# A change to a kernel

A Trainium2 kernel in raw Bass. Each change is traced through the code before it is run; then its result is given, and at the end why.

## The inputs

From the reference program:

~~~python
D_MODEL = 1024
BATCH = 1
SEQ = 512
DEPTH = 2
N_META = 16
GRID_W = 64
EPS = 1e-6
MLA_HEADS = D_MODEL // 128
MLA_NOPE = 64
MLA_ROPE = 32
MLA_V = 64
MLA_Q_RANK = D_MODEL // 4
MLA_KV_RANK = D_MODEL // 8
ROPE_THETA = 10000.0
Q_BLOCK = 128
NAT_HEADS = D_MODEL // 128
NAT_DIM = 64
WIN_ROWS = 8
WIN_COLS = 16
HY_WIDTH = D_MODEL // 2
HY_ORDER = 2
HY_SHORT = 3
HY_BANDS = 16
HY_EMB = 1 + 2 * HY_BANDS
HY_FFN = 64
HY_DIRS = 2
HY_TARGET = 1e-2
HY_MIN_RATE = math.log(1.0 / HY_TARGET) / 1.5
HY_MAX_RATE = math.log(1.0 / HY_TARGET) / 0.3
CF_WIDTH = D_MODEL // 2
CF_KERNEL = 31
MOE_GROUPS = 4
MOE_EXPERTS = 8
MOE_TOPK = 2
MOE_HIDDEN = D_MODEL // 4
A_IN_SIZES = (MLA_Q_RANK, MLA_KV_RANK, MLA_ROPE, NAT_HEADS * NAT_DIM, NAT_HEADS * NAT_DIM, NAT_HEADS * NAT_DIM)
A_OUT_WIDTH = MLA_HEADS * MLA_V + NAT_HEADS * NAT_DIM
C_IN_WIDTH = (HY_ORDER + 1) * HY_WIDTH + 2 * CF_WIDTH
C_OUT_WIDTH = HY_WIDTH + CF_WIDTH
~~~

The reference program's inputs, by name, type and shape:

~~~text
x: float32 [1, 512, 1024]
meta_tokens: float32 [16, 1024]
norm_mix: float32 [2, 1024]
norm_ffn: float32 [2, 1024]
norm_final: float32 [1024]
a_w_in: float32 [1, 1024, 1952]
mla_q_norm: float32 [1, 256]
mla_w_uq: float32 [1, 256, 768]
mla_kv_norm: float32 [1, 128]
mla_w_ukv: float32 [1, 128, 1024]
nat_rpb: float32 [1, 8, 15, 31]
a_w_out: float32 [1, 1024, 1024]
c_w_in: float32 [1, 1024, 2560]
hy_short_w: float32 [1, 3, 1536]
hy_short_b: float32 [1, 1536]
hy_ffn_w1: float32 [1, 33, 64]
hy_ffn_b1: float32 [1, 64]
hy_ffn_w2: float32 [1, 64, 64]
hy_ffn_b2: float32 [1, 64]
hy_ffn_w3: float32 [1, 64, 2048]
hy_sin_freq: float32 [1, 64]
hy_log_decay: float32 [1, 2, 2, 512]
hy_bias: float32 [1, 2, 512]
cf_dw_w: float32 [1, 31, 512]
cf_dw_b: float32 [1, 512]
cf_ln_g: float32 [1, 512]
cf_ln_b: float32 [1, 512]
c_w_out: float32 [1, 1024, 1024]
moe_w_group: float32 [2, 1024, 4]
moe_b_group: float32 [2, 4]
moe_w_router: float32 [2, 4, 1024, 8]
moe_b_router: float32 [2, 4, 8]
moe_w1: float32 [2, 4, 8, 1024, 256]
moe_w3: float32 [2, 4, 8, 1024, 256]
moe_w2: float32 [2, 4, 8, 256, 1024]
~~~

## The kernel

This version passes the check below. Parts that the changes do not touch are left out, as marked.

~~~python
import math
from contextlib import ExitStack
import numpy as np
import concourse.bass as bass
from concourse import mybir
F32 = mybir.dt.float32
I32 = mybir.dt.int32
ALU = mybir.AluOpType
ACT = mybir.ActivationFunctionType
AX = mybir.AxisListType
P = 128
D = 1024
KC = D // P
META = 16
SEQ = 512
T = META + SEQ
HT = T // 2
NT = 5
EPS = 1e-6
HEADS = 8
NOPE, ROPE, VD = 64, 32, 64
QK = NOPE + ROPE
QR, KVR = 256, 128
WIN_ROWS, WIN_COLS, GRID_W = 8, 16, 64
GROUPS, EXPERTS, HID = 4, 8, 256
NE = GROUPS * EXPERTS
NL = GROUPS + NE
# ... lines 28 to 30 left out
NX = (2 * T - 1) // CAP
SLOTS = (NE + NX) * CAP
HYW = 512
HYC = HYW // P
# ... lines 35 to 39 left out
FC = 5
FL = T // 2 + 1
FT = 3
# ... lines 43 to 46 left out
def rows_of(t):
    return P if t < 4 else META
# ... lines 49 to 52 left out
def time_cols(t):
    return slice(META + P * t, META + P * t + P) if t < 4 else slice(0, META)
def tile_cols(t):
    return slice(P * t, P * t + rows_of(t))
class Chain:
    def __init__(self, sem):
        self.sem, self.n = sem, 0
    def link(self, eng, ins):
        self.n += 1
        ins.then_inc(self.sem, 1)
        eng.wait_ge(self.sem, self.n)
def build(nc, A):
# ... lines 65 to 72 left out
    def clear(*sems):
        for s in sems:
# ... lines 75 to 79 left out
    with top:
        sb = scope_alloc(top)
        ps = top.enter_context(nc.psum_tensor("ps", [P, 8, 512], F32))
# ... lines 83 to 94 left out
        s_router = sem("router_loaded")
        router_loads = ((router_b, "router_b"), (later, "later"), (valid, "valid"), (first, "first"),
                        (expert_tab, "expert_tab"))
        dve_chain, act_chain = Chain(sem("dve_chain")), Chain(sem("act_chain"))
# ... lines 99 to 106 left out
        def load_gain(sp, gbc, gain):
            sp.dma_start(gbc[:, :], gain).then_inc(s_gain, 16)
# ... lines 109 to 114 left out
        with nc.Block() as block:
            @block.sync
            def _(sp):
                for t in range(NT):
                    sp.dma_start(h[0:rows_of(t), t, :], A["x"][0, P * t:P * t + P, :] if t < 4 else A["meta_tokens"]).then_inc(s_in[t], 16)
                load_gain(sp, gain0, A["norm_mix0"])
                sp.dma_start(ident[:, :], A["ident"]).then_inc(s_ident, 16)
                for dst, name in router_loads:
                    src = A[name]
                    sp.dma_start(dst[:, :] if len(src.shape) == 2 else dst[:, :, :], src).then_inc(s_router, 16)
# ... lines 125 to 135 left out
                dve.wait_ge(s_one, 2)
        def clear_slots(eng):
            rows = [xs[n:n + P, :] for n in range(0, SLOTS, P)] + [ys[n:n + P, :] for n in range(NE * CAP, SLOTS, P)]
# ... lines 139 to 145 stand in the diff
                al = scope_alloc(scope)
                ms, rt, rs = (al(f"{tag}_{n}", [P, NT]) for n in ("ms", "rt", "rs"))
                with nc.Block() as block:
                    @block.sync
                    def _(sp):
                        for dst, src, done in also:
                            sp.dma_start(dst, src).then_inc(done, 16)
                        if store is not None:
                            s_out = sem("output_stored")
                            for t in range(tiles):
                                sp.wait_ge(s_xn, t + 1)
                                sp.dma_start(store[0, P * t:P * t + P, :], xn[:, t, :]).then_inc(s_out, 16)
                            sp.wait_ge(s_out, 16 * tiles)
                    @block.scalar
                    def _(act):
                        act.wait_ge(s_ms, 1)
                        act.activation(rt[:, :], ms[:, :], ACT.Sqrt).then_inc(s_rt, 1)
                        if yT is not None:
                            for t in range(NT):
                                act.wait_ge(s_tp, 2 * t + 1)
                                act.copy(yT[:, 0:4, time_cols(t)],
                                         ps[:, (2 * t) % 8, :].rearrange("p (c n) -> p c n", c=4)[:, :, 0:rows_of(t)]
                                         ).then_inc(s_ea, 1)
                    @block.vector
                    def _(dve):
                        dve.wait_ge(s_squares, tiles)
                        dve.tensor_scalar(ms[:, :], ssq[:, :], 1.0 / D, EPS, ALU.mult, ALU.add).then_inc(s_ms, 1)
                        dve.wait_ge(s_rt, 1)
                        dve_chain.link(dve, dve.reciprocal(rs[:, :], rt[:, :]))
                        dve.wait_ge(s_gain, 16)
                        for t in range(NT if yT is not None else tiles):
                            r = rows_of(t)
                            dve.scalar_tensor_tensor(out=xn[0:r, t, :], in0=h[0:r, t, :], scalar=rs[0:r, t:t + 1],
                                                     in1=gbc[0:r, :], op0=ALU.mult, op1=ALU.mult).then_inc(s_xn, 1)
                        if yT is not None:
                            for t in range(NT):
                                dve.wait_ge(s_tp, 2 * t + 2)
                                dve.tensor_copy(yT[:, 4:8, time_cols(t)],
                                                ps[:, (2 * t + 1) % 8, :].rearrange("p (c n) -> p c n", c=4)[:, :, 0:rows_of(t)]
                                                ).then_inc(s_ed, 1)
                        else:
                            dve.wait_ge(s_xn, tiles)
                    @block.tensor
                    def _(pe):
                        if yT is None:
                            return
                        for t in range(NT):
                            r = rows_of(t)
                            pe.wait_ge(s_xn, t + 1)
                            xc = xn[0:r, t, :].rearrange("p (q c) -> p c q", c=KC)
                            for half in range(2):
                                if t == 4:
                                    pe.wait_ge(s_ed if half else s_ea, 1)
                                bank = (2 * t + half) % 8
# ... lines 200 to 205 stand in the diff
                sp.dma_start(wo[:, k, :], w[k * P:(k + 1) * P, :]).then_inc(s_wo, 16)
        def out_phase(tag, chunk, wo, s_wo, cols, tiles, prefetch, scratch):
            s_job, s_add = sem_again("out_product"), sem_again("out_added")
            with nc.Block() as block:
# ... lines 210 to 213 left out
                def _(pe):
                    pe.wait_ge(s_wo, 16 * KC)
                    for j in range(2 * tiles):
# ... lines 217 to 219 left out
                        for k in range(KC):
                            last = pe.matmul(ps[0:rows_of(t), j % 8, :], chunk(k)[:, cols(t)], wo[:, k, n * 512:(n + 1) * 512],
                                             start=k == 0, stop=k == KC - 1)
                        last.then_inc(s_job, 1)
                @block.vector
                def _(dve):
                    for j in range(2 * tiles):
                        t, n = divmod(j, 2)
                        r = rows_of(t)
# ... lines 229 to 231 left out
                    dve.wait_ge(s_add, 2 * tiles)
# ... lines 233 to 242 left out
        def expert_weights(L, ring_scope):
# ... lines 244 to 246 left out
            def ral(name, shape):
                return ring_scope.enter_context(nc.sbuf_tensor(f"m{L}_{name}", shape, F32, side="right"))
            w1, w3, w2 = ral("w1", [P, RING, KC, HID]), ral("w3", [P, RING, KC, HID]), ral("w2", [P, RING, 2, D])
# ... lines 250 to 256 left out
            gbc, scratch = ral("gain", [P, D]), ral("squares", [P, D])
            def prefetch(sp):
                load_gain(sp, gbc, A[f"norm_ffn{L}"])
# ... lines 260 to 262 left out
            return w1, w3, w2, s_w13, s_w2, load_w13, load_w2, gbc, scratch, prefetch
        def moe_phase(L, weights, ring_scope, tiles, ahead, gain):
            tag = f"m{L}_"
            def sems(*names):
                return [sem_again("moe_" + n) for n in names]
            with ExitStack() as moe:
                al = scope_alloc(moe)
                gate = al(tag + "gate", [P, 2, NT])
                posi = al(tag + "posi", [P, 2, NT], I32)
                xe = al(tag + "extra", [1, NX + 1], I32)
                with ExitStack() as scope:
                    al = scope_alloc(scope)
# ... lines 275 to 289 stand in the diff
            m4, oh4, g4, ohv = (al(tag + n, [P, NT, 4]) for n in ("m4", "oh4", "g4", "oh4_valid"))
            el, e2, eq = al(tag + "el", [P, NT, 8]), al(tag + "e2", [P, NT, 8]), al(tag + "eq", [P, NT, 8])
# ... lines 292 to 297 left out
            nt, ntb, cnt = al(tag + "nt", [NE, 1]), al(tag + "ntb", [NE, P]), al(tag + "count", [NE, 1])
            bcol, bend, ind, ind2 = al(tag + "bcol", [NE, 1]), al(tag + "bend", [NE, 1]), al(tag + "ind", [NE, NX]), al(tag + "ind2", [NE, NX])
            s_lg, s_ga, s_ex, s_M, s_cum, s_nt, s_base, s_ind, s_xe = sems(
                "logits", "differences", "exps", "choices", "ranks", "tiles", "bases", "extras", "extra_experts")
# ... lines 302 to 306 left out
            row = lambda ap, n: ap.unsqueeze(1).to_broadcast([P, NT, n])
            NB = (T - 1) // CAP
# ... lines 309 to 320 stand in the diff
                            pe.matmul(ps[:, 5, t * NE:(t + 1) * NE], ones[:, :], M[:, k, :], start=k == 0, stop=False)
                        pe.matmul(ps[:, 5, t * NE:(t + 1) * NE], later[:, :], M[:, t, :], start=t == 0, stop=True)
# ... lines 323 to 338 left out
                def _(dve):
                    def do(ins):
                        dve_chain.link(dve, ins)
# ... lines 342 to 345 left out
                    def both(*ins):
                        for i in ins:
                            i.then_inc(dve_chain.sem, 1)
                        dve_chain.n += len(ins)
                        dve.wait_ge(dve_chain.sem, dve_chain.n)
# ... lines 351 to 359 stand in the diff
                    tt(oh4[:, :, :], G, wide(col(GM), 4), ALU.is_equal)
                    tt(oh4[:, :, :], oh4[:, :, :], row(first[:, 0:4], 4), ALU.mult)
# ... lines 362 to 365 left out
                    both(dve.tensor_tensor(by_group(M[:, :, :]), by_group(Lg[:, :, GROUPS:NL]), each(oh4[:, :, :]), ALU.mult),
# ... lines 367 to 381 left out
                    both(*(dve.tensor_tensor(by_group(OH[:, k, :, :]), oh[:, k, :, :].unsqueeze(2).to_broadcast([P, NT, GROUPS, EXPERTS]),
# ... lines 383 to 421 left out
        def scatter_phase(tag, xn, posi, tiles):
            s_sc = sem(tag + "rows_scattered")
            with nc.Block() as block:
                @block.gpsimd
                def _(pool):
                    for t in range(tiles):
                        for k in range(2):
                            r = rows_of(t)
                            pool.indirect_dma_start(xs[:, :], bass.IndirectOffsetOnAxis(posi[0:r, k, t:t + 1], 0),
                                                    xn[0:r, t, :], None).then_inc(s_sc, 16)
                    pool.wait_ge(s_sc, 2 * tiles * 16)
        def expert_phase(tag, sems, weights, xe):
            w1, w3, w2, s_w13, s_w2, load_w13, load_w2 = weights[0:7]
            with ExitStack() as scope:
# ... lines 436 to 441 left out
                s_x = sems(*(f"x_{r}" for r in range(RING)))
                s_yo = sems("y_out_0", "y_out_1")
                s_tx, s_txc, s_ab, s_sg, s_hd, s_th, s_thc, s_y, s_yd = sems(
                    "x_turned", "xT_copied", "hidden_products", "silu_done", "hidden_ready", "hidden_turned", "hT_copied",
                    "y_product", "y_copied")
                s_ew, s_ex, s_eo = sems("extra_weights", "extra_x", "extra_y_out")
                s_turning, = sems("turning")
# ... lines 449 to 491 left out
                def silu(act, e, bank):
                    act.wait_ge(s_ab, e + 1)
                    act.activation(sg[UP, :], ps[C, bank, 0:HID], ACT.Silu).then_inc(s_sg, 1)
# ... lines 495 to 498 left out
                def hide(dve, e, bank):
                    dve.wait_ge(s_sg, e + 1)
                    dve.tensor_tensor(hd[:, :], sg[UP, :], ps[UP, bank, 0:HID], ALU.mult).then_inc(s_hd, 1)
# ... lines 502 to 673 left out
        with ExitStack() as last:
          al = scope_alloc(last)
          mT = al("mT", [P, KC, T])
          with ExitStack() as attn:
# ... lines 678 to 684 left out
            with ExitStack() as scope:
                al = scope_alloc(scope)
                yT = al("yT_a", [P, KC, T])
                R = 4
                s_w = [sem_again(f"projection_w{j}_loaded") for j in range(R)]
                wr = al("a1_w", [P, R, KC, P])
                with ExitStack() as s2:
                    xn = scope_alloc(s2)("xn_a", [P, NT, D])
# ... lines 693 to 700 left out
                s_wnv, s_job, s_ea, s_ed = sem("a1_wnv_loaded"), sem("a1_product"), sem("a1_act_copied"), sem("a1_dve_copied")
# ... lines 702 to 879 left out
            with ExitStack() as scope:
# ... lines 881 to 894 left out
                MLA_SCALE, NAT_SCALE = QK ** -0.5, NOPE ** -0.5
# ... lines 896 to 907 left out
                with nc.Block() as block:
# ... lines 909 to 916 left out
                    def _(pe):
                        for n in range(STEPS + PVLAG + NT):
# ... lines 919 to 935 left out
                            if m >= 0 and m % (2 * NT) == NT and m // NT < NH:
# ... lines 937 to 942 left out
                                for k in range(2):
                                    for kc in range(NT):
                                        for i in range(2):
                                            at = (g + i) % HEADS * VD
# ... lines 947 to 963 left out
                    def _(dve):
                        for n in range(STEPS + LAG):
                            if n < STEPS:
# ... lines 967 to 973 left out
                                if g >= HEADS and t == 0:
                                    dve.wait_ge(s_bias, HEADS)
                                    dve.wait_ge(s_tr, NT * (g - 1))
                                    if g < HEADS + 2:
                                        dve.memset(Pb[0:META, g % 2, 4, META:T], 0.0).then_inc(s_cl, 1)
# ... lines 979 to 983 left out
                                else:
                                    row = prob(n)
                                    if t < 4:
                                        bias = tb[:, g - HEADS, :, :].rearrange("p a b -> p (a b)")
                                        at = (6 - 2 * t) * GRID_W
                                        dve.scalar_tensor_tensor(
                                            out=row[:, META:T], in0=ps[0:r, 2 * s, :], scalar=NAT_SCALE,
                                            in1=bias[:, at:at + SEQ], op0=ALU.mult, op1=ALU.add).then_inc(dve_chain.sem, 1)
# ... lines 992 to 1008 left out
                    def _(act):
                        for n in range(STEPS + PVLAG + NT):
                            if NT * HEADS <= n - LAG < STEPS:
                                copy_turned(act, act.copy, n - LAG)
                            if n < STEPS:
# ... lines 1014 to 1018 left out
                                if g < HEADS:
                                    if t == 0 and g >= 2:
                                        act.wait_ge(s_tr, NT * (g - 1))
                                    act.activation(halves(prob(n)), pair(n % 2, slice(0, r)), ACT.Exp, bias=ng[0:r, b:b + 1],
                                                   scale=MLA_SCALE, accum_out=sm[0:r, b:b + 1]).then_inc(s_ex, 1)
# ... lines 1024 to 1044 left out
          weights = expert_weights(0, ring)
# ... lines 1046 to 1048 left out
        with ExitStack() as conv:
# ... lines 1050 to 1055 left out
            dft = al("dft", [P, 2, FT, FC * P])
            idft = al("idft", [P, 2 * FC, FL])
# ... lines 1058 to 1061 left out
            ntc = al("neg_time", [P, 2, FT])
            ck = al("ck", [P, FC])
# ... lines 1064 to 1067 left out
            with ExitStack() as scope:
                al = scope_alloc(scope)
                yT = al("yT_c", [P, KC, T])
                R = 6
                s_w = [sem_again(f"projection_w{j}_loaded") for j in range(R)]
                wr = al("c1_w", [P, R, KC, P])
                with ExitStack() as s2:
                    xn = scope_alloc(s2)("xn_c", [P, NT, D])
                    norm_phase("nrm2", gain, xn, yT, also=[(wr[:, j, :, :], A["wc"][j], s_w[j]) for j in range(R)])
                ahead.close()
# ... lines 1078 to 1084 stand in the diff
                cw = al("cf_w", [P, HYC, CFK])
                cb = al("cf_b", [P, HYC])
                s_dw = sem("c1_depthwise")
# ... lines 1088 to 1092 left out
                small = [(feat[:, :], "feat"), (w1[:, :], "hy_ffn_w1"), (w2[:, :], "hy_ffn_w2"), (vec[:, :], "hy_vec"),
                         (w3[0:HY_FFN, :, :], "hy_ffn_w3"), (eld[:, :, :], "log_decay"), (ntc[:, :, :], "neg_time"),
                         (ck[:, :], "ck"), (hb[:, :, :], "hy_bias")]
# ... lines 1096 to 1103 left out
                s_taps, s_pad, s_job, s_ea, s_ed, s_cv = (sem(f"c1_{n}") for n in (
                    "taps_loaded", "pads_set", "product", "act_copied", "gated", "short_done"))
                with nc.Block() as block:
                    @block.sync
                    def _(sp):
                        sp.dma_start(sw[:, :, :], A["short_w"]).then_inc(s_taps, 16)
                        sp.dma_start(sbias[:, :], A["short_b"]).then_inc(s_taps, 16)
                        sp.dma_start(cw[:, :, :], A["cf_w"]).then_inc(s_taps, 16)
                        sp.dma_start(cb[:, :], A["cf_b"]).then_inc(s_taps, 16)
                        for j in range(NJ):
                            if j >= R:
                                sp.wait_ge(s_job, j - R + 1)
                                sp.dma_start(wr[:, j % R, :, :], A["wc"][j]).then_inc(s_w[j % R], 16)
                            if j == 0:
                                for dst, name in small:
                                    sp.dma_start(dst, A[name]).then_inc(s_ld, 16)
                        sp.dma_start(dft[:, :, :, :], A["dft"]).then_inc(s_tables, 16)
                        sp.dma_start(idft[:, :, :], A["idft"]).then_inc(s_tables, 16)
                    @block.tensor
                    def _(pe):
                        for j in range(NJ):
# ... lines 1125 to 1131 stand in the diff
                                pe.wait_ge(s_ld, LD)
                                for n in range(2):
                                    last = pe.matmul(ps[HF, 6 + n, 0:FL], w1[:, :], feat[:, n * FL:(n + 1) * FL],
# ... lines 1135 to 1138 left out
                            elif j == 6:
                                pe.wait_ge(s_sin, 1)
                                pe.wait_ge(s_ed, 2)
# ... lines 1142 to 1147 left out
                            for n in range(2):
                                for c in range(KC):
                                    last = pe.matmul(ps[:, 2 * s + n, 0:HT], wr[:, j % R, c, :],
                                                     yT[:, c, n * HT:(n + 1) * HT], start=c == 0, stop=c == KC - 1)
                            last.then_inc(s_job, 1)
# ... lines 1153 to 1158 stand in the diff
                                act.activation(hid[HF, :, :], arg[:, :, :], ACT.Sin).then_inc(s_sin, 1)
                            if i == 3:
                                act.wait_ge(s_ld, LD)
# ... lines 1162 to 1164 left out
                            if i >= 2:
                                act.wait_ge(s_ed, i - 1)
                            act.activation(halves(sg[:, i % 2, :]), pair((2 * i) % 4), ACT.Sigmoid).then_inc(s_ea, 1)
                        for j in range(NHY):
                            act.wait_ge(s_job, NG + j + 1)
# ... lines 1170 to 1175 stand in the diff
                        def depthwise(count):
                            nonlocal taps
                            for n in range(taps, min(taps + count, CFK * HYC)):
# ... lines 1179 to 1183 left out
                                else:
                                    dve.wait_ge(s_dw, n - 1)
                                    ins = dve.scalar_tensor_tensor(out=cc[:, c, :], in0=x, scalar=cw[:, c, k:k + 1],
# ... lines 1187 to 1189 left out
                        def affine(k):
# ... lines 1191 to 1193 left out
                            dve_chain.link(dve, dve.tensor_scalar(arg[:, :, :], ps[HF, 6:8, 0:FL], vec[:, k:k + 1], vec[:, 2:3],
                                                                  ALU.add, ALU.mult))
                            dve_chain.link(dve, dve.tensor_scalar(kk[:, :, :], arg[:, :, :], 1.0 / (2 * math.pi), MAGIC, ALU.mult, ALU.add))
                            dve_chain.link(dve, dve.tensor_scalar(kk[:, :, :], kk[:, :, :], MAGIC, None, ALU.subtract))
                            for part in TURN:
                                dve_chain.link(dve, dve.scalar_tensor_tensor(out=arg[:, :, :], in0=kk[:, :, :], scalar=-part, in1=arg[:, :, :],
                                                                             op0=ALU.mult, op1=ALU.add))
                            dve.tensor_scalar(arg[:, :, :], arg[:, :, :], PI_IN, -PI_IN, ALU.min, ALU.max).then_inc(s_arg, 1)
                        dve_chain.link(dve, dve.memset(glu[:, :, :], 0.0))
                        dve_chain.link(dve, dve.memset(w3[HY_FFN:P, :, :], 0.0))
                        dve_chain.link(dve, dve.memset(hid[HY_FFN:P, :, :], 0.0))
                        dve.memset(xp[:, :, :], 0.0).then_inc(s_pad, 1)
                        dve.wait_ge(s_taps, 64)
                        dve.wait_ge(s_ld, LD)
                        affine(0)
                        for i in range(HYC):
                            dve.wait_ge(s_ea, i + 1)
                            dve.wait_ge(s_job, 2 * i + 2)
                            dve.tensor_tensor(halves(glu[:, i, PAD31:PAD31 + T]), pair((2 * i + 1) % 4), halves(sg[:, i % 2, :]),
                                              ALU.mult).then_inc(s_ed, 1)
                            dve.wait_ge(s_ed, i + 1)
                            if i == 1:
                                depthwise(20)
                            if i == 2:
# ... lines 1218 to 1232 stand in the diff
                            if j < NHY - 1:
                                depthwise(8)
                        depthwise(CFK * HYC)
                        dve.wait_ge(s_dw, CFK * HYC)
            with ExitStack() as scope:
                al = scope_alloc(scope)
                CD = al("CD", [P, 2 * FC, HYW])
                FS = al("FS", [P, 4 * FT, HYW])
                product = al("product", [P, 2 * FC, HYW])
                zt = al("zt", [P, 2, FT, HYW])
# ... lines 1243 to 1245 left out
                s_f, s_dec, s_fe, s_fs = (sem(f"c2_{n}") for n in ("filter_product", "decay", "filter_decayed", "filter_ready"))
                s_tp, s_zt, s_sp, s_se, s_ab, s_cx, s_iv, s_z = (sem(f"c2_{n}") for n in (
                    "z_turned", "z_copied", "spectrum", "spectrum_copied", "z_spectrum", "product_ready", "inverse", "z_ready"))
                s_zero, s_uv = sem("c2_padding_zero"), sem("c2_filter_sums")
                with nc.Block() as block:
                    def filters(pe, o, t):
                        n, r = FT * o + t, fold_rows(t)
                        if n:
                            pe.wait_ge(s_fe, n)
                        if o:
                            pe.wait_ge(s_cx, FC)
# ... lines 1257 to 1261 left out
                    def turn_z(pe, o):
                        pe.wait_ge(s_zf, HYC * (o + 1))
                        for i in range(2 * FT):
                            t, g = divmod(i, 2)
                            r = fold_rows(t)
                            if i >= 2:
                                pe.wait_ge(s_zt, 2 * FT * o + i - 1)
                            if o:
                                pe.wait_ge(s_z, HYC)
# ... lines 1271 to 1280 stand in the diff
                                pe.wait_ge(s_se, 2 * FC * o + i - 1)
# ... lines 1282 to 1299 stand in the diff
                                pe.wait_ge(s_cx, FC * o + m - 1)
                            for g in range(2):
                                for t in range(FT):
                                    last = pe.matmul(ps[0:r, 2 * (m % 2) + g, :], dft[:, g, t, m * P:m * P + r], zt[:, g, t, :],
# ... lines 1304 to 1315 stand in the diff
                    @block.tensor
                    def _(pe):
                        filters(pe, 0, 0)
                        turn_z(pe, 0)
                        for t in range(1, FT):
# ... lines 1321 to 1325 left out
                        for c in range(HYC):
                            if c < FT:
# ... lines 1328 to 1334 left out
                    def decays(act, o):
                        for t in range(FT):
                            r = fold_rows(t)
                            if FT * o + t >= 1:
                                act.wait_ge(s_fe, FT * o + t)
                            for v in range(2):
                                act.activation(dec[0:r, v, :, :], eld[0:r, o::2, :], ACT.Exp,
                                               scale=ntc[0:r, v, t:t + 1]).then_inc(s_dec, 1)
                    def copy_zt(act, o):
                        for i in range(2 * FT):
                            t, g = divmod(i, 2)
                            r = fold_rows(t)
                            act.wait_ge(s_tp, 2 * FT * o + i + 1)
                            if t == FT - 1:
                                act.wait_ge(s_zero, 1)
                            act.copy(zt[0:r, g, t, :], ps[0:r, 4 + g, :]).then_inc(s_zt, 1)
                    def scale_spectrum(act, o):
# ... lines 1352 to 1358 stand in the diff
                        for v in range(2):
                            act.activation(dec[0:r, v, :, :], eld[0:r, 0::2, :], ACT.Exp,
                                           scale=ntc[0:r, v, 0:1]).then_inc(s_dec, 1)
                        copy_zt(act, 0)
                        for t in range(1, FT):
                            r = fold_rows(t)
                            act.wait_ge(s_fe, t)
                            for v in range(2):
                                act.activation(dec[0:r, v, :, :], eld[0:r, 0::2, :], ACT.Exp,
                                               scale=ntc[0:r, v, t:t + 1]).then_inc(s_dec, 1)
                        scale_spectrum(act, 0)
                        decays(act, 1)
                        act.wait_ge(s_cx, FC)
# ... lines 1372 to 1374 left out
                    def _(pool):
                        pool.memset(zt[:, :, FT - 1, :], 0.0).then_inc(s_zero, 1)
                        pool.memset(product[:, 2 * (FC - 1):2 * FC, :], 0.0).then_inc(s_zero, 1)
                        for n in range(2 * FT):
                            r, t = fold_rows(n % FT), n % FT
                            if n == FT:
                                pool.wait_ge(s_sp, 2 * FC)
                            pool.wait_ge(s_uv, 2 * n + 2)
                            pool.tensor_tensor(FS[0:r, 4 * t:4 * t + 2, :], uv[0:r, 0, :, :], uv[0:r, 1, :, :], ALU.add).then_inc(s_fs, 1)
                    def fold_filters(dve, o, t):
# ... lines 1385 to 1391 left out
                        if o:
                            dve.wait_ge(s_cx, FC)
                            if t:
                                dve.wait_ge(s_z, t)
                        fil = tm[:, :, :].rearrange("p (v d) c -> p v d c", v=2)
                        dve.tensor_tensor(tm[0:r, :, :], ps[0:r, 0:4, :], dec[0:r, :, :, :].rearrange("p v d c -> p (v d) c"),
                                          ALU.mult).then_inc(s_fe, 1)
                        dve.wait_ge(s_fe, n + 1)
# ... lines 1400 to 1407 left out
                    def multiply_spectra(dve, o):
                        dve.wait_ge(s_uv, 2 * FT * (o + 1))
                        dve.wait_ge(s_zero, 2)
                        if o:
                            dve.wait_ge(s_z, HYC)
                        for m in range(FC):
                            bank = 2 * (m % 2)
                            r = spectrum_rows(m)
                            dve.wait_ge(s_ab, FC * o + m + 1)
                            dve.wait_ge(s_se, 2 * FC * o + 2 * m + 2)
                            if FC * o + m:
                                dve.wait_ge(s_cx, FC * o + m)
# ... lines 1420 to 1424 left out
                            for k, (at, odd) in enumerate(rows):
                                dve_chain.link(dve, dve.tensor_tensor(product[at, 2 * m + odd, :], tm[at, 0, :], tm[at, 1, :], ALU.subtract))
                                op = dve.tensor_tensor(product[at, 2 * m + 1 - odd, :], tm[at, 2, :], tm[at, 3, :], ALU.add)
                                if k == len(rows) - 1:
                                    op.then_inc(s_cx, 1)
                                else:
                                    dve_chain.link(dve, op)
                    def unfold(dve, o, c):
                        dve.wait_ge(s_iv, HYC * o + c + 1)
                        dve.wait_ge(s_cx, FC * (o + 1))
                        if not o:
                            dve.wait_ge(s_uv, 2 * (FT + min(c + 1, FT)))
                        if HYC * o + c:
                            dve.wait_ge(s_z, HYC * o + c)
                        bank = 4 + 2 * (c % 2)
                        t1 = tm[:, 2 * (c % 2):2 * (c % 2) + 2, :].rearrange("p a b -> p (a b)")[:, 0:T]
                        parts = ((slice(0, FL), slice(0, FL), ALU.add), (slice(FL, T), slice(FL - 2, 0, -1), ALU.subtract))
                        for at, mirror, op in parts:
                            ins = dve.scalar_tensor_tensor(out=t1[:, at], in0=hy[:, c, at], scalar=hb[:, o, c:c + 1],
                                                           in1=ps[:, bank, mirror], op0=ALU.mult, op1=ALU.add)
                        dve_chain.link(dve, ins)
                        for at, mirror, op in parts:
                            ins = dve.tensor_tensor(t1[:, at], t1[:, at], ps[:, bank + 1, mirror], op)
                        dve_chain.link(dve, ins)
                        dve.tensor_tensor(hy[:, c, :], t1, gates[:, HYC * o + c, :], ALU.mult).then_inc(s_z, 1)
                    @block.vector
                    def _(dve):
# ... lines 1452 to 1455 left out
                        for c in range(HYC):
# ... lines 1457 to 1459 left out
                            dve.wait_ge(s_z, c + 1)
# ... lines 1461 to 1465 left out
            with ExitStack() as scope:
# ... lines 1467 to 1475 left out
                weights = expert_weights(1, ring)
                JOBS = 2 * (NT - 1)
                with nc.Block() as block:
                    @block.sync
                    def _(sp):
                        for k in range(KC):
                            sp.dma_start(wo[:, k, :], A["c_w_out"][k * P:(k + 1) * P, :]).then_inc(s_wz if k < HYC else s_wc, 16)
                        sp.dma_start(lg[:, :, :], A["ln_gb"]).then_inc(s_ld, 16)
# ... lines 1484 to 1532 left out
                    def _(act):
# ... lines 1534 to 1536 left out
                        for c in range(HYC):
                            act.wait_ge(s_xc, c + 1)
                            act.activation(cc[:, c, :], cc[:, c, :], ACT.Silu, bias=lg[:, 1, c:c + 1],
                                           scale=lg[:, 0, c:c + 1]).then_inc(s_out, 1)
# ... lines 1541 to 1547 left out
        with ahead:
            xn = scope_alloc(ahead)("xn_out", [P, NT, D])
            norm_phase("nrm4", gain, xn, None, NT - 1, store=A["out"])
def tables():
# ... lines 1552 to 1573 left out
    count = np.where(n == T // 2, 0.5, 1.0)
    dft = np.zeros((FT * P, 2, FC * P))
# ... lines 1576 to 1661 left out
~~~

## The check

Each version is built for the chip and then run in the instruction-level simulator with its race detector on. The run must end, and the outputs must be finite and agree with the reference within bounds. A version can fail by a data race, a semaphore race, a deadlock, NaN or inf, wrong values, a read of memory that it has not written, or a refusal by the build. The simulator fills memory that was never written with NaN and refuses most reads of bytes that still belong to an earlier tile.

## Change 1, to the kernel above

~~~diff
--- before.py
+++ after.py
@@ -139,7 +139,9 @@
             for r in rows:
                 eng.dma_start(r, A["zeros"]).then_inc(s_clear, 16)
             eng.wait_ge(s_clear, 16 * len(rows))
-        def norm_phase(tag, gbc, xn, yT, tiles=NT, also=(), store=None):
+        def logit_place(t):
+            return (2 * t if t < NT - 1 else 1), P // 2
+        def norm_phase(tag, gbc, xn, yT, tiles=NT, also=(), store=None, router=None):
             s_ms, s_rt, s_xn = (sem_again(f"norm_{n}") for n in ("mean_ready", "root_ready", "xn_ready"))
             s_tp, s_ea, s_ed = sem_again("norm_turned"), sem_again("norm_act_copied"), sem_again("norm_dve_copied")
             with ExitStack() as scope:
@@ -200,6 +202,17 @@
                                 for c in range(4):
                                     last = pe.transpose(ps[:, bank, c * P:c * P + r], xc[:, 4 * half + c, :], ident[0:r, 0:r])
                                 last.then_inc(s_tp, 1)
+                        if router is not None:
+                            wr, s_loaded, count, s_lg = router
+                            pe.wait_ge(s_loaded, count)
+                            for t in range(NT):
+                                pe.wait_ge(s_ea, t + 1)
+                                pe.wait_ge(s_ed, t + 1)
+                                bank, at = logit_place(t)
+                                for c in range(KC):
+                                    last = pe.matmul(ps[0:rows_of(t), bank, at:at + NL], yT[:, c, time_cols(t)], wr[:, c, :],
+                                                     start=c == 0, stop=c == KC - 1)
+                            last.then_inc(s_lg, 1)
             clear(s_gain, s_squares, s_ms, s_rt, s_xn, s_tp, s_ea, s_ed)
         def load_out_weights(sp, wo, w, s_wo):
             for k in range(KC):
@@ -275,15 +288,17 @@
                     xn = al(tag + "xn", [P, NT, D])
                     yT = al(tag + "yT", [P, KC, T])
                     wr = al(tag + "router_w", [P, KC, NL])
-                    norm_phase(f"nrm{2 * L + 1}", weights[-3], xn, yT, tiles, ((wr[:, :, :], A[f"router_w{L}"], s_router),))
-                    route_phase(L, tag, sems, al, yT, wr, gate, posi, xe)
+                    s_lg, = sems("logits")
+                    norm_phase(f"nrm{2 * L + 1}", weights[-3], xn, yT, tiles, ((wr[:, :, :], A[f"router_w{L}"], s_router),),
+                               router=(wr, s_router, 16 * (len(router_loads) + L + 1), s_lg))
+                    route_phase(L, tag, sems, al, gate, posi, xe)
                     scatter_phase(tag, xn, posi, tiles)
                 expert_phase(tag, sems, weights, xe)
                 ring_scope.close()
                 gbc = on_right(ahead, tag + "next_gain", [P, D])
                 combine_phase(tag, sems, gate, posi, tiles, gbc, gain)
                 return gbc
-        def route_phase(L, tag, sems, al, yT, wr, gate, posi, xe):
+        def route_phase(L, tag, sems, al, gate, posi, xe):
             br, val = router_b[:, L, :], valid[:, L, :]
             xrow = expert_tab[:, NE + 1:NE + 1 + NX]
             Lg = al(tag + "logits", [P, NT, NL])
@@ -309,12 +324,6 @@
             with nc.Block() as block:
                 @block.tensor
                 def _(pe):
-                    pe.wait_ge(s_router, 16 * (len(router_loads) + L + 1))
-                    for t in range(NT):
-                        for c in range(KC):
-                            last = pe.matmul(ps[0:rows_of(t), t, 0:NL], yT[:, c, time_cols(t)], wr[:, c, :],
-                                             start=c == 0, stop=c == KC - 1)
-                    last.then_inc(s_lg, 1)
                     pe.wait_ge(s_M, 1)
                     for t in range(NT):
                         for k in range(t):
@@ -351,9 +360,10 @@
                     do(dve.memset(Lg[:, NT - 1, :], 0.0))
                     dve.wait_ge(s_router, 16 * (len(router_loads) + L + 1))
                     dve.wait_ge(s_lg, 1)
-                    both(dve.tensor_tensor(Lg[:, 0:NT - 1, :], ps[:, 0:NT - 1, 0:NL],
+                    at = logit_place(0)[1]
+                    both(dve.tensor_tensor(Lg[:, 0:NT - 1, :], ps[:, 0:2 * (NT - 1):2, at:at + NL],
                                            br.unsqueeze(1).to_broadcast([P, NT - 1, NL]), ALU.add),
-                         dve.tensor_tensor(Lg[0:META, NT - 1, :], ps[0:META, NT - 1, 0:NL], br[0:META, :], ALU.add))
+                         dve.tensor_tensor(Lg[0:META, NT - 1, :], ps[0:META, logit_place(NT - 1)[0], at:at + NL], br[0:META, :], ALU.add))
                     G = Lg[:, :, 0:4]
                     reduce(col(GM), G, ALU.max)
                     dve.tensor_tensor(m4[:, :, :], G, wide(col(GM), 4), ALU.subtract).then_inc(s_ga, 1)
@@ -1078,7 +1088,7 @@
                 NJ, NG, NHY = 20, 8, 12
                 xp = al("c1_padded", [P, 2, T + 2])
                 glu = al("glu", [P, HYC, T + 2 * PAD31])
-                tap = al("c1_tap", [P, T])
+                tap = al("c1_tap", [P, 2, T])
                 sg = al("c1_sigmoid", [P, 2, T])
                 sw = al("short_w", [P, NHY, 3])
                 sbias = al("short_b", [P, NHY])
@@ -1125,7 +1135,7 @@
                             s = j % 4
                             if j >= 4:
                                 if j - 4 >= NG:
-                                    pe.wait_ge(s_ea, HYC + j - 4 - NG + 1)
+                                    pe.wait_ge(s_ea, HYC + 2 * (j - 4 - NG) + 1)
                                 else:
                                     pe.wait_ge(s_ed if j % 2 else s_ea, (j - 4) // 2 + 1)
                             if j == 1:
@@ -1153,6 +1163,7 @@
                     @block.scalar
                     def _(act):
                         act.wait_ge(s_pad, 1)
+                        act.wait_ge(s_taps, 64)
                         for i in range(HYC):
                             if i in (1, 3):
                                 act.wait_ge(s_arg, (i + 1) // 2)
@@ -1170,6 +1181,9 @@
                             if j >= 2:
                                 act.wait_ge(s_cv, j - 1)
                             act.copy(halves(xp[:, j % 2, 1:T + 1]), pair((NG + j) % 4)).then_inc(s_ea, 1)
+                            act.wait_ge(s_ea, HYC + 2 * j + 1)
+                            act.activation(tap[:, j % 2, :], xp[:, j % 2, 0:T], ACT.Identity, bias=sbias[:, j:j + 1],
+                                           scale=sw[:, j, 0:1]).then_inc(s_ea, 1)
                     @block.vector
                     def _(dve):
                         taps = 0
@@ -1218,15 +1232,12 @@
                                 affine(1)
                                 depthwise(20)
                         for j in range(NHY):
-                            x = xp[:, j % 2, :]
-                            dve.wait_ge(s_ea, HYC + j + 1)
-                            if j:
-                                dve.wait_ge(s_cv, j)
-                            dve_chain.link(dve, dve.tensor_scalar(tap[:, :], x[:, 0:T], sw[:, j, 0:1], sbias[:, j:j + 1], ALU.mult, ALU.add))
-                            dve_chain.link(dve, dve.scalar_tensor_tensor(out=tap[:, :], in0=x[:, 1:T + 1], scalar=sw[:, j, 1:2],
-                                                                         in1=tap[:, :], op0=ALU.mult, op1=ALU.add))
+                            x, y = xp[:, j % 2, :], tap[:, j % 2, :]
+                            dve.wait_ge(s_ea, HYC + 2 * j + 2)
+                            dve_chain.link(dve, dve.scalar_tensor_tensor(out=y, in0=x[:, 1:T + 1], scalar=sw[:, j, 1:2],
+                                                                         in1=y, op0=ALU.mult, op1=ALU.add))
                             dve.scalar_tensor_tensor(out=hy[:, j, :] if j < HYC else gates[:, j - HYC, :], in0=x[:, 2:T + 2], scalar=sw[:, j, 2:3],
-                                                     in1=tap[:, :], op0=ALU.mult, op1=ALU.add).then_inc(s_cv, 1)
+                                                     in1=y, op0=ALU.mult, op1=ALU.add).then_inc(s_cv, 1)
                             if j < HYC:
                                 dve.wait_ge(s_cv, j + 1)
                                 fold(dve, j)
@@ -1271,10 +1282,12 @@
                             for c in range(HYC):
                                 last = pe.transpose(ps[0:r, 4 + g, c * P:(c + 1) * P], zf[:, c, g, P * t:P * t + r], ident[:, :])
                             last.then_inc(s_tp, 1)
+                    def spectrum_bank(o):
+                        return 0 if o else 6
                     def filter_spectrum(pe, o):
                         pe.wait_ge(s_fs, 2 * FT * (o + 1))
                         if o:
-                            pe.wait_ge(s_z, HYC)
+                            pe.wait_ge(s_fe, 2 * FT)
                         for i in range(2 * FC):
                             m, g = divmod(i, 2)
                             if i >= 2:
@@ -1282,18 +1295,19 @@
                             sources = ((0, 1), (3, 2))[g]
                             if m < 4:
                                 for t in range(FT):
-                                    last = pe.matmul(ps[:, 6 + g, :], dft[:, g, t, m * P:(m + 1) * P],
+                                    last = pe.matmul(ps[:, spectrum_bank(o) + g, :], dft[:, g, t, m * P:(m + 1) * P],
                                                      FS[:, 4 * t + sources[m // 2], :], start=t == 0, stop=t == FT - 1)
                             else:
                                 for odd in range(2):
                                     at = 32 * odd
                                     for t in range(FT):
-                                        last = pe.matmul(ps[at:at + 32, 6 + g, :], dft[:, g, t, 4 * P + at:4 * P + at + 32],
+                                        last = pe.matmul(ps[at:at + 32, spectrum_bank(o) + g, :], dft[:, g, t, 4 * P + at:4 * P + at + 32],
                                                          FS[:, 4 * t + sources[odd], :], start=t == 0, stop=t == FT - 1)
                             last.then_inc(s_sp, 1)
                     def z_spectrum(pe, o):
                         pe.wait_ge(s_zt, 2 * FT * (o + 1))
                         pe.wait_ge(s_fe, FT * (o + 1))
+                        pe.wait_ge(s_se, 2 * FC * (o + 1))
                         for m in range(FC):
                             r = spectrum_rows(m)
                             if m >= 2:
@@ -1304,12 +1318,12 @@
                                                      start=t == 0, stop=t == FT - 1)
                             last.then_inc(s_ab, 1)
                     def inverse(pe, o, c):
-                        pe.wait_ge(s_cx, FC * (o + 1))
                         pe.wait_ge(s_se, 2 * FC * (o + 1))
                         if c >= 2:
                             pe.wait_ge(s_z, HYC * o + c - 1)
-                        for g in range(2):
-                            for m in range(FC):
+                        for m in range(FC):
+                            pe.wait_ge(s_cx, FC * o + m + 1)
+                            for g in range(2):
                                 last = pe.matmul(ps[:, 4 + 2 * (c % 2) + g, 0:FL], product[:, 2 * m + g, c * P:(c + 1) * P],
                                                  idft[:, 2 * m + g, :], start=m == 0, stop=m == FC - 1)
                         last.then_inc(s_iv, 1)
@@ -1352,7 +1366,7 @@
                         for i in range(2 * FC):
                             r = spectrum_rows(i // 2)
                             act.wait_ge(s_sp, 2 * FC * o + i + 1)
-                            act.mul(CD[0:r, i, :], ps[0:r, 6 + i % 2, :], ck[0:r, i // 2:i // 2 + 1]).then_inc(s_se, 1)
+                            act.mul(CD[0:r, i, :], ps[0:r, spectrum_bank(o) + i % 2, :], ck[0:r, i // 2:i // 2 + 1]).then_inc(s_se, 1)
                     @block.scalar
                     def _(act):
                         r = fold_rows(0)
~~~

### Trace

1. The diff, hunk by hunk.
- `logit_place(t)`: banks 0, 2, 4, 6 for t = 0..3 and bank 1 for t = 4, at column 64. `norm_phase` gains `router`.
- Norm PE: router matmuls follow the transposes, with waits on `s_loaded`, `s_ea`, `s_ed`, and increment `s_lg`.
- `moe_phase`: takes `s_lg`, passes the router tuple, drops `yT` and `wr` from `route_phase`.
- Route PE loses its logits matmuls; route DVE reads banks 0:8:2 and bank 1, columns 64:100.
- Short convolution: `tap` becomes [P, 2, T]; ACT does the first tap with Identity; `s_ea` counts two per job; DVE drops `wait_ge(s_cv, j)`.
- `spectrum_bank(o)`: 6 and 7 for o = 0, 0 and 1 for o = 1; the wait on `s_z` in `filter_spectrum` becomes one on `s_fe`; `z_spectrum` gains an `s_se` wait.
- `inverse`: m becomes the outer loop, with a wait on `s_cx` for each m.

2. Router operands. `yT[:, c, time_cols(t)]` has c 0..3 from ACT (`s_ea`) and 4..7 from DVE (`s_ed`). Both copy loops go in tile order, so waits for t+1 on both cover all eight chunks. `wr` arrives through `also`, and `s_router` must reach 16*(5+0+1) = 96 for L = 0 and 112 for L = 1, every DMA so far. Weights and activations are both present. The output is 36 fp32 columns inside one bank, and each group opens with `start=c == 0`. These operands are legal.

3. Router bytes against the transposes. Tile 0 fills bank 0 at columns 0:512; tile 4 later writes only `c * P:c * P + 16`, which is 0:16, 128:144, 256:272, 384:400. Logits of tile 0 use 64:100, so no byte of tile 4 is overwritten. These transposes do not accumulate, so the bits cleared by the matmul's start harm nothing. By bytes this is clean.

4. Router banks against the readers. Is each bank free of ACT and DVE when PE writes it?
- t = 1: bank 2, last read by ACT copy 1; `s_ea >= 2` closes it. t = 2 and t = 3 match, with banks 4 and 6 at 3 and 4.
- t = 4: bank 1, last read by DVE copy 4; `s_ed >= 5` closes it.
- t = 0: bank 0 is read by ACT copy 0 and again by ACT copy 4, since `(2 * t) % 8` is 0 at t = 4. PE waits only for `s_ea >= 1` and `s_ed >= 1`. Copy 4 starts at `s_tp >= 9`, after half 0 of tile 4, and increments `s_ea` to 5.

After half 0, PE does four short transposes into bank 1 and then starts eight matmuls into bank 0, if `wr` has arrived. The earlier `pe.wait_ge(s_ed if half else s_ea, 1)` also asks only for 1. No wait orders copy 4 against these matmuls. The copy covers all 128 partitions, and so do the matmuls: every quadrant of bank 0 is shared.

The Trainium skill's PSUM page says that a TensorE write and a ScalarE read in one bank and quadrant at once raise `PSUM_COLLISION`, even at disjoint columns, and that semaphores must guard by bank, not address. The column offset of 64 does not answer that. This stays open as a PSUM conflict.

5. Route phase. The norm block precedes the route block. DVE waits `s_lg >= 1`, set by the last matmul of tile 4; PE matmuls complete in program order. Slice `0:8:2` gives banks 0, 2, 4, 6, matching `logit_place`; the META rows come from bank 1. The later rank matmuls use bank 5, which holds no logits, after `s_M`. `s_lg` is obtained twice under "logits"; the body of `sem_again` and the clear of this semaphore are left out, so nothing is concluded from them.

6. Short convolution, ACT. `s_ea` is 4 after the sigmoids. Job 0 copies (5), waits 5, then does Identity (6). Job 5 gives 15 and 16; job 11 gives 27 and 28. Identity reads `xp[:, j % 2, 0:T]`: column 0 from the memset under `s_pad`, the rest from the copy. `sw` and `sbias` come under the new `s_taps` 64, four DMAs of 16. PE job 12 reuses job 8's slot and waits 4+0+1 = 5, its copy; job 19 waits 4+14+1 = 19, copy 7. The counts agree.

7. Short convolution, DVE. Job j waits 4+2j+2, the Identity of j. Is `tap[:, j % 2]` still in use by job j-2? ACT waited `s_cv >= j - 1` before copy j, so the last operation of j-2 had finished. The next in-place operation goes through `dve_chain`, and the final one increments `s_cv`. The dropped self-wait protected one shared buffer; two buffers and this ACT wait replace it. `tap` grows by 2112 bytes per partition; the scope's total cannot be formed.

8. Spectrum banks for o = 1. Banks 0 and 1 were last written by `filters(1, t)` and read by the fold, which increments `s_fe` to 6; `pe.wait_ge(s_fe, 2 * FT)` waits for 6. The product reads of o = 0 ended at `s_cx >= 5`, which `filters` already required. `CD` is rewritten by ACT only after `act.wait_ge(s_cx, FC)`. Removing the `s_z` wait leaves banks 6 and 7 alone, since they are no longer written there.

9. Does the new `s_se` wait in `z_spectrum` deadlock if PE runs it before `filter_spectrum`? The caller lines are left out. Already before the change, m = 2 waited `s_cx >= 1`, `multiply_spectra` m = 0 waited `s_se >= 2`, and that needs the filter spectrum. The reverse order would have hung then, so the filter spectrum comes first and 10 or 20 is reachable. The wait keeps m = 0 off banks 0 and 1 until ACT has read them.

10. `inverse`. For o = 0, m = 0 waits 1, m = 4 waits 5; for o = 1, 6 to 10. Each `s_cx` increment follows a chained subtract and, in the last chunk, chained earlier rows. The zero rows come under `s_zero` before any multiply. The interleaved g groups are in different banks (4 and 5, or 6 and 7), so their starts do not clear each other. While PE waits on `s_cx` for each m, DVE is in `multiply_spectra` and reads banks 0 to 3. This is ordered.

11. Weighing. The convolution and spectrum changes close by their counts. The one fault in the printed lines is in step 4, first met in the L = 0 router norm: the tile 0 router matmuls write bank 0 while ACT copy 4 may still read it. The missing order is certain; that the detector judges by bank and not by byte is the uncertain part, since the bytes are disjoint. The forecast is a race report on a PSUM bank.

Verdict before the run: it fails with a data race (chance of passing: 42 in 100).

### Result

The version failed with a data race.

~~~text
PsumBankConflict: PSUM bank conflict (core 0): Activation READ(ps) and the earlier PE WRITE(ps) both use PSUM bank 0, partitions 0-31, and nothing orders them: the earlier instruction is PE instruction #1219 and engine Activation is only synchronized with PE instructions through #1207.
Prior Instruction I-3522 :  PE Matmult out=[dt.float32@ps_set+64:[[4096, 128], [1, 36]]] in=[dt.float32@m0_router_w_set+252:[[288, 128], [1, 36]], dt.float32@m0_yT_set+3712:[[4224, 128], [1, 128]]] start_tensor_calc=False stop_tensor_calc=True tile_size=(128, 128) tile_position=(0, 0) 
Current Instruction I-3439 : ACT TensorCopy wait:S[norm_turned]>=9 out=[dt.float32@m0_yT_set:[[4224, 128], [528, 4], [1, 16]]] in=[dt.float32@ps_set:[[4096, 128], [128, 4], [1, 16]]]  update:S[norm_act_copied]++1
~~~

## Trying a fix

Step 4 found this fault: PE instruction #1219, a router matmul at `ps_set+64`, meets ACT's `norm_turned>=9` copy in bank 0, ACT being synchronized only through PE #1207. The tile 0 matmuls must wait until `s_ea` counts copy 4; the other tiles' waits already cover their banks' last reads.

~~~diff
--- before.py
+++ after.py
@@ -207,5 +207,5 @@
                             pe.wait_ge(s_loaded, count)
                             for t in range(NT):
-                                pe.wait_ge(s_ea, t + 1)
+                                pe.wait_ge(s_ea, t + 1 if t else NT)
                                 pe.wait_ge(s_ed, t + 1)
                                 bank, at = logit_place(t)
~~~

At t = 0 PE waits for `s_ea` 5, so both ACT reads of bank 0 are over before the logits are written. ACT needs only `s_tp` 9 for copy 4, and PE has issued all transposes by then, so no cycle arises. Later tiles keep their counts and the logits stay in the norm block. The remaining risk is a fault hidden behind the first one, in the convolution or spectrum changes or in left-out lines such as `sem_again`. Chance of passing: 85 in 100.

The patched version passed the check.

The run confirms that with `s_ea` at `NT` the bank 0 conflict is gone and that it hid no second fault; the patched version was not run on a chip. The patch cures the fault. It gives up an overlap: tile 0 comes first, so the router matmuls of tiles 1 to 3 now also follow copy 4. Doing tile 0 after them would keep it. The convolution and spectrum hunks were not run apart from each other.

## Why change 1 failed

The deciding rule comes from the message and from the Trainium skill's PSUM page: two engines need an order per bank and quadrant, whichever columns they touch. Before the change the logits were in `route_phase`'s own `nc.Block()`, entered after the norm block with its copies. A chip would be harmed if the two overlap (not run): the page reports `PSUM_COLLISION`, status 1004 and mostly wrong data for the colliding reads.

The trace in hindsight. The forecast was right, and step 4 decided it. The result settles the doubt in step 11 whether the detector judges by bank despite disjoint bytes: it does. Step 5 left the clearing of `s_lg` open because the body of `sem_again` is left out, and step 9 inferred the order of the unprinted callers from existing waits. Both pieces of code stand unchanged in the patched version, which passed. The trace named no second fault, and the last run showed none.

To carry over. When matmuls move into a block whose PSUM banks wrap around, find for each target bank the last copy that reads it, including the wrapped tile, and check that the wait reaches that copy's count; disjoint columns in one bank and quadrant do not replace it.
